# A change to a kernel

A Trainium2 kernel in Tile. Each change is traced through the code before it is run; then its result is given, and at the end why.

## The inputs

From the reference program:

~~~python
D_MODEL = 1024
BATCH = 1
SEQ = 1024
DEPTH = 2
N_MIXERS = 2
EXPAND = 2
D_INNER = EXPAND * D_MODEL
A_CHUNK = 128
A_GROUPS = 8
A_GROUP_DIM = D_INNER // A_GROUPS
B_HEADDIM = 64
B_HEADS = D_INNER // B_HEADDIM
B_GROUPS = 8
B_HEADS_PER_GROUP = B_HEADS // B_GROUPS
B_STATE = 128
B_CONV = 4
B_CHUNK = 128
B_GN = B_GROUPS * B_STATE
B_CONV_DIM = D_INNER + 2 * B_GN
B_IN_DIM = D_INNER + B_CONV_DIM + B_HEADS
N_A_LAYERS = (DEPTH + 1) // N_MIXERS
N_B_LAYERS = DEPTH // N_MIXERS
NORM_EPS = 1e-6
LN_EPS = 1e-5
kernel_name = "hybrid_sgu_ssd_interleaved"
_drawn_inputs = setup_inputs
def setup_inputs(seed: int = 0) -> dict:
    key = jax.random.key(seed)
    ks = jax.random.split(key, 20)
    f32 = jnp.float32
    nA, nB = N_A_LAYERS, N_B_LAYERS
    x = jax.random.normal(ks[0], (BATCH, SEQ, D_MODEL), f32)
    norm_w = 1.0 + 0.02 * jax.random.normal(ks[1], (DEPTH, D_MODEL), f32)
    final_norm_w = 1.0 + 0.02 * jax.random.normal(ks[2], (D_MODEL,), f32)
    a_w_in = jax.random.normal(ks[3], (nA, D_MODEL, 3 * D_INNER), f32) * D_MODEL ** -0.5
    a_ln_w = 1.0 + 0.02 * jax.random.normal(ks[4], (nA, D_INNER), f32)
    a_ln_b = 0.02 * jax.random.normal(ks[5], (nA, D_INNER), f32)
    a_w_s = jax.random.normal(ks[6], (nA, A_GROUPS, A_CHUNK, A_CHUNK), f32) * A_CHUNK ** -0.5
    a_b_s = 1.0 + 0.1 * jax.random.normal(ks[7], (nA, A_GROUPS, A_CHUNK), f32)
    a_w_out = jax.random.normal(ks[8], (nA, D_INNER, D_MODEL), f32) * D_INNER ** -0.5
    b_w_in = jax.random.normal(ks[9], (nB, D_MODEL, B_IN_DIM), f32) * D_MODEL ** -0.5
    b_conv_w = jax.random.normal(ks[10], (nB, B_CONV, B_CONV_DIM), f32) * B_CONV ** -0.5
    b_conv_b = 0.02 * jax.random.normal(ks[11], (nB, B_CONV_DIM), f32)
    dt0 = jnp.exp(jax.random.uniform(ks[12], (nB, B_HEADS), f32, np.log(1e-3), np.log(1e-1)))
    b_dt_bias = dt0 + jnp.log(-jnp.expm1(-dt0))
    b_a_log = jnp.log(jax.random.uniform(ks[13], (nB, B_HEADS), f32, 1.0, 16.0))
    b_d_skip = 1.0 + 0.1 * jax.random.normal(ks[14], (nB, B_HEADS), f32)
    b_norm_w = 1.0 + 0.02 * jax.random.normal(ks[15], (nB, D_INNER), f32)
    b_w_out = jax.random.normal(ks[16], (nB, D_INNER, D_MODEL), f32) * D_INNER ** -0.5
    return {"x": x, "norm_w": norm_w, "final_norm_w": final_norm_w,
            "a_w_in": a_w_in, "a_ln_w": a_ln_w, "a_ln_b": a_ln_b, "a_w_s": a_w_s, "a_b_s": a_b_s,
            "a_w_out": a_w_out,
            "b_w_in": b_w_in, "b_conv_w": b_conv_w, "b_conv_b": b_conv_b, "b_dt_bias": b_dt_bias,
            "b_a_log": b_a_log, "b_d_skip": b_d_skip, "b_norm_w": b_norm_w, "b_w_out": b_w_out}
def setup_inputs(seed=0):
    import zlib
    import numpy as np
    out = dict(_drawn_inputs(seed))
    spreads = {}
    factors = {'final_norm_w': 2.783,
     'a_ln_w': 7.191,
     'a_ln_b': 6.761,
     'b_conv_b': 3.19,
     'b_norm_w': 4.342}
    for name, (base, spread) in spreads.items():
        noise = np.random.default_rng([zlib.crc32(name.encode()), seed]).standard_normal(out[name].shape)
        drawn = base * np.exp(spread * noise) if base else spread * noise
        out[name] = __import__('jax').numpy.asarray(drawn.astype(out[name].dtype))
    for name, factor in factors.items():
        out[name] = (out[name] * factor).astype(out[name].dtype)
    return out
~~~

## The kernel

This version passes the check below. Parts that the changes do not touch are left out, as marked.

~~~python
from contextlib import ExitStack, nullcontext
import concourse.bass as bass
import concourse.tile as tile
from concourse import mybir
from concourse.masks import make_identity
from concourse._compat import with_exitstack
F32 = mybir.dt.float32
F32R = mybir.dt.float32r
AF = mybir.ActivationFunctionType
ALU = mybir.AluOpType
PSUM = bass.MemoryType.PSUM
DRAM = bass.MemoryType.DRAM
P = 128
T = 1024
D = 1024
DI = 2048
NT = T // P
KD = D // P
KI = DI // P
G = 8
# ... lines 21 to 45 left out
):
# ... lines 47 to 50 left out
    b_w_in, b_w_out = b_w_in[0], b_w_out[0]
    cst = ctx.enter_context(tc.tile_pool(name="cst", bufs=1))
    sb = ctx.enter_context(tc.tile_pool(name="sb", bufs=1))
# ... lines 54 to 56 left out
    dr = ctx.enter_context(tc.tile_pool(name="dr", bufs=1, space=DRAM))
    def s8(shape, name, dt=F32):
        return sb.tile(shape, dt, name=name, tag="s8", bufs=16)
    def q4(shape, name):
        return sb.tile(shape, F32, name=name, tag="q4", bufs=6)
    def k2(shape, name, dt=F32):
        return sb.tile(shape, dt, name=name, tag="k2", bufs=3)
    def k1(shape, name):
        return sb.tile(shape, F32, name=name, tag="k1", bufs=3)
    def tiny(shape, name):
        return sb.tile(shape, F32, name=name, tag="tiny", bufs=8)
    def wr(shape, name="wr"):
        return sb.tile(shape, F32, name=name, tag="wr", bufs=4)
    def wh(shape):
        return sb.tile(shape, F32R, name="wh", tag="wh", bufs=3)
    def wl(shape):
        return sb.tile(shape, F32R, name="wl", tag="wl", bufs=3)
    def acc(name):
        return ps[0].tile([P, 512], F32, name=name, tag="acc", bufs=6)
    def acc2(name):
        return ps[0].tile([P, 2, 512], F32, name=name, tag="acc2", bufs=2)
    n_sm = [2]
    def sm(name):
        return ps[0].tile([P, 512], F32, name=name, tag="sm", bufs=n_sm[0])
# ... lines 81 to 84 left out
    def split(hi, lo, src, eng=None, sign=1.0):
# ... lines 86 to 89 left out
        return (eng or nc.vector).tensor_tensor(out=lo, in0=src, in1=hi.bitcast(F32), op=ALU.subtract)
    def load_raw(srcs, kt):
        raw = wr([P, kt, sum(s.shape[1] for s in srcs)])
# ... lines 93 to 98 left out
    def load_w(srcs, kt):
        raw = load_raw(srcs, kt)
        hi, lo = wh(raw.shape), wl(raw.shape)
        split(hi, lo, raw)
        return hi, lo
    def mm3(o, l, r, start, stop, more=False):
        kw = dict(skip_group_check=more)
        nc.tensor.matmul(out=o, lhsT=l[0], rhs=r[0], start=start, stop=False, **kw)
        nc.tensor.matmul(out=o, lhsT=l[0], rhs=r[1], start=False, stop=False, **kw)
        nc.tensor.matmul(out=o, lhsT=l[1], rhs=r[0], start=False, stop=stop, **kw)
# ... lines 109 to 121 left out
    def rsqrt(dst, src, scale, eps, n, rows=P):
# ... lines 123 to 130 left out
    nc.gpsimd.affine_select(out=mask, in_=ones, pattern=[[1, P]], compare_op=ALU.is_ge,
                            fill=0.0, base=0, channel_multiplier=-1)
# ... lines 133 to 139 left out
    class Block:
        def __init__(self, H, W, token_major, done, eng=nc.vector, cols=256):
# ... lines 142 to 144 left out
        def load(self, kh, j):
            self.b[kh, j] = load_raw(self.W(kh, j), 4)
# ... lines 147 to 156 left out
        def prep(self, n, lo=None):
            b, TT = self.b, self.eng.tensor_tensor
            if n in (4, 6):
                self.sums()
            if n == 4:
                TT(out=b[1, 0], in0=b[1, 0], in1=self.t2, op=ALU.subtract)
            if n == 7:
                TT(out=b[0, 1], in0=b[1, 1], in1=b[0, 1], op=ALU.subtract)
            src = {1: b[0, 0], 2: b[1, 0], 4: b[1, 0], 7: b[0, 1], 3: b[1, 1]}.get(n)
            if src is None:
                src = self.t1 if n == 5 else self.t2
            h_, l_ = wh([P, 4, self.cols]), wl([P, 4, self.cols])
            split(h_, l_, src, lo)
            self.Y[n] = (h_, l_)
# ... lines 171 to 225 left out
    def v_block(gp):
        def done(name, i, a, b):
# ... lines 228 to 239 left out
        def W(kh, j):
# ... lines 241 to 244 left out
    def head():
        blk = v_block(0)
        V, S, G = nc.vector, nc.scalar, nc.gpsimd
        TTv, TTg = V.tensor_tensor, G.tensor_tensor
        rows, F, TP, ss, rs = {}, {}, {}, {}, {}
# ... lines 250 to 282 left out
        def lo(name, t, src):
            h_, l_ = part(name, t)
# ... lines 285 to 287 left out
        def yhi(n, src, eng=S.copy):
            blk.Y[n] = (wh([P, 4, 256]), wl([P, 4, 256]))
            eng(out=blk.Y[n][0], in_=src)
        def ylo(n, src, eng=TTv):
            eng(out=blk.Y[n][1], in0=src, in1=blk.Y[n][0].bitcast(F32), op=ALU.subtract)
        def again(t):
            h_, l_ = part("A12", t)
# ... lines 295 to 301 left out
        def s4(t, eng=TTg):
# ... lines 303 to 313 left out
        for kh, j in ((0, 0), (1, 0), (0, 1), (1, 1)):
# ... lines 315 to 392 left out
        for kh, j in ((0, 0), (1, 0), (0, 1), (1, 1)):
# ... lines 394 to 422 left out
    bnw = lambda c, th: par[:, (160, 208)[th] + c:(161, 209)[th] + c]
    convb = lambda c: par[:, 176 + c:177 + c]
    for gp in range(G // 2):
# ... lines 426 to 429 left out
        if gp == 1:
            ws = q4([P, G, P], "ws")
            nc.sync.dma_start(out=ws, in_=a_w_s[0].rearrange("g t s -> t g s"))
            nc.gpsimd.affine_select(out=ws, in_=ws, pattern=[[0, G], [-1, P]], compare_op=ALU.is_ge,
                                    fill=0.0, base=0, channel_multiplier=1)
# ... lines 435 to 437 left out
            addb_d = dr.tile([P, G, 2, P], F32, name="addb_d")
            for h in range(2):
                tp = sm("tp")
# ... lines 441 to 445 left out
                tp = sm("tp")
                nc.tensor.matmul(out=tp, lhsT=ones, rhs=wc, start=True, stop=True)
                ab = q4([P, 4, 2, P], "ab")
# ... lines 449 to 460 left out
    for g in range(G):
        v = s8([P, NT, 256], "v")
# ... lines 463 to 470 left out
        y = s8([P, 2, T], "y")
        def done_zu(name, i, a, b):
# ... lines 473 to 475 left out
            if j == 0:
# ... lines 477 to 479 left out
                nc.scalar.activation(ym, a, AF.Silu)
# ... lines 481 to 483 left out
        Block(HS, lambda kh, j: [a_w_in[kh * 512:(kh + 1) * 512, j * DI + g * 256:j * DI + (g + 1) * 256]],
              False, done_zu).run(behind={6: normalize})
        for m in range(2):
            c = g * 2 + m
            for th in range(2):
                mx = sm("mx")
# ... lines 490 to 498 left out
        yd = dr.tile([P, 2, T], F32, name=f"y_d{g}")
        y_d.append(yd)
        nc.gpsimd.dma_start(out=yd, in_=y)
    class Out:
        ORDER = (1, 7, 2, 6, 4, 5, 3)
        def __init__(self, src, w, scale, res, accs, keep, ran):
# ... lines 505 to 511 stand in the diff
            return self.half(th, nb)[tt]
        def load_a(self, i, kh, c):
            if c % 2 == 0:
                self.A[i, kh, c // 2] = s8([P, 4, 512], "ya")
            raw = self.a(i, kh, c)
            g = 4 * kh + c
            src = self.src[g][:, :, i * 512:(i + 1) * 512]
# ... lines 519 to 525 stand in the diff
        def load_b(self, kh, nb, q):
            t = self.B[kh, nb, q] = s8([P, 4, 512], "wb")
            nc.sync.dma_start(out=t, in_=self.wv(kh, nb, q))
        def b12_plus(self, kh, q):
            t = self.B[0, 1, q]
            nc.scalar.mul(t, t, -1.0)
            nc.gpsimd.dma_start(out=t, in_=self.wv(kh, kh, q), accum_op=ALU.add)
        def a(self, i, kh, c):
            return self.A[i, kh, c // 2][:, 2 * (c % 2):2 * (c % 2) + 2, :]
        def b(self, kh, nb, c):
            return self.B[kh, nb, c // 2][:, 2 * (c % 2):2 * (c % 2) + 2, :]
        def prep(self, n, c):
            if (n, c) in self.ops:
                return
            self.fetch(n, c)
# ... lines 541 to 546 stand in the diff
            split(xh, xl, x, sign=-1.0 if n == 6 else 1.0)
# ... lines 548 to 553 stand in the diff
            elif n == 7:
                if c == 0:
                    self.b12_plus(1, 1)
                self.add(B(0, 0, c), y)
            elif n == 2:
                nc.scalar.mul(y, y, -1.0)
        def add(self, dst, src):
            nc.gpsimd.dma_start(out=dst, in_=src, accum_op=ALU.add)
# ... lines 562 to 567 stand in the diff
                self.add(A(0, 1, c), A(0, 0, c))
            elif n == 4:
                if c % 2 == 0:
                    self.b12_plus(0, c // 2)
                self.add(A(1, 0, c), A(1, 1, c))
        def fetch(self, n, c):
            need = {1: (("a", 0, 0), ("b", 0, 0), ("b", 0, 1)), 11: (("a", 0, 0), ("b", 0, 0)),
                    2: (("a", 0, 1), ("b", 1, 0)), 22: (("a", 1, 1),), 4: (("b12", 0, 1),),
                    5: (("b", 1, 1),)}.get(n, ())
            if n in ((4,) if self.scale is None else (1, 11)):
                need += ("a", 1, 0),
            for kind, i, k in need:
                at = kind, i, k, c if kind == "a" else c // 2
                if at not in self.had:
                    self.had.add(at)
                    (self.load_a if kind == "a" else self.load_b)(*at[1:])
        def product(self, n, hook=None):
            if n in (1, 2, 5):
                self.acc[n] = self.accs(n)
            if n == 4:
                t = s8([P, 4, 512], "u")
# ... lines 589 to 594 left out
            for c in range(4):
                self.prep(n, c)
                at = seq.index((n, c)) + 1
                if at < len(seq) and seq[at][0] in self.ran:
                    self.prep(*seq[at])
# ... lines 600 to 602 left out
                X, Y = self.ops.pop((n, c))
                for i in range(4):
                    for k in range(2):
                        mm3(o[i], [m[:, k, i * P:(i + 1) * P] for m in X], [m[:, k, :] for m in Y],
# ... lines 607 to 616 left out
                    yield
        def prep_last(self, c):
            if c % 2 == 0:
                self.Y3.append((s8([P, 4, 512], "yh", F32R), s8([P, 4, 512], "yl", F32R)))
            s_ = slice(2 * (c % 2), 2 * (c % 2) + 2)
            split(self.Y3[-1][0][:, s_], self.Y3[-1][1][:, s_], self.b(1, 1, c))
        def prep_unit(self, i, eng=None):
            h_, l_ = wh([P, 8, P]), wl([P, 8, P])
            for q in range(2):
                s_ = slice(4 * q, 4 * q + 4)
                split(h_[:, s_], l_[:, s_], self.A[0, 1, q][:, :, i * P:(i + 1) * P], eng)
            self.ops[3, i] = h_, l_
        def last_mm(self, i):
            o = self.acc[3] = self.acc[5]
            Yh, Yl = zip(*self.Y3)
            if (3, i) not in self.ops:
                self.prep_unit(i)
            X = self.ops.pop((3, i))
# ... lines 635 to 637 left out
        def post(self, n, i):
# ... lines 639 to 653 left out
            if n in (2, 4, 5, 3):
                th, nb = {2: (0, 0), 4: (1, 0), 5: (1, 1), 3: (0, 1)}[n]
                r = self.row(th, i, nb)
                self.soon(n, i, lambda: nc.vector.tensor_tensor(out=r, in0=a, in1=r, op=ALU.add))
                self.soon(n, i + 1, lambda: self.square(th, i, nb))
        def flush(self):
            while self.late:
                self.late.pop(0)()
        def soon(self, n, i, f):
            if i < 3 or n in (5, 3):
                f()
            else:
                self.late.append(f)
        def square(self, th, tt, nb):
# ... lines 668 to 671 left out
            nc.scalar.activation(junk, self.row(th, tt, nb), AF.Square, accum_out=ss[:, nb:nb + 1])
            if nb == 0:
# ... lines 674 to 684 left out
        def rstd_b(self, th, tt):
            ss = self.ss.pop((th, tt))
            rsqrt_b(ss[:, 3:4], ss[:, 2:3], self.guess.pop((th, tt)), 1)
            return ss[:, 3:4]
    h1_d = [dr.tile([P, D], F32, name=f"h1_d{t}") for t in range(NT)]
    ao = Out(y_d, a_w_out, None, lambda t, nb: xr[t][:, nb * 512:(nb + 1) * 512],
             lambda n: [f("ao") for f in {1: (acc, acc, acc, acc), 2: (acc, acc, sm, sm), 5: (sm, sm, acc, acc)}[n]],
             True, Out.ORDER)
    H2 = {}
    nwb = q4([P, D], "nwb")
    nc.sync.dma_start(out=nwb, in_=norm_w[1, :].partition_broadcast(P))
    f01_d = dr.tile([P, 4, 512], F32, name="f01_d")
    def store_h1(th, tt, nb):
        nc.scalar.dma_start(out=h1_d[th * 4 + tt][:, nb * 512:(nb + 1) * 512], in_=ao.row(th, tt, nb))
    def hook_a(n, c):
        if n == 7:
            ao.fetch(2, c), ao.fetch(22, c)
        elif n in (2, 6, 4):
            if n > 2:
                ao.fetch({6: 4, 4: 5}[n], c)
            ao.sums(n, c)
    for n in (1, 7, 2, 6, 4):
        for _ in ao.product(n, hook_a):
            pass
# ... lines 709 to 718 left out
    for f in range(2):
        nc.sync.dma_start(out=dsk[f * 64:(f + 1) * 64, :], in_=dskv[f].partition_broadcast(64))
    nA = hv[:, 2:3]
    nc.scalar.activation(nA, hv[:, 1:2], AF.Exp)
    nc.vector.tensor_scalar(nA, nA, -1.0, None, ALU.mult)
    c0 = DI + DI + 2048
# ... lines 725 to 731 stand in the diff
            if u is not None:
# ... lines 733 to 744 stand in the diff
        w1 = k2([P, 8, 64], "wdt", F32R)
        split(w1[:, :, 0:32], w1[:, :, 32:64], raw)
        nc.vector.tensor_tensor(out=raw[:, 4:8], in0=raw[:, 4:8], in1=raw[:, 0:4], op=ALU.subtract)
        w0 = sb.tile([P, 4, 64], F32R, name="wdt", tag="k1", bufs=3)
        split(w0[:, :, 0:32], w0[:, :, 32:64], raw[:, 4:8])
        return [w1[:, 0:4], w0], [w1[:, 0:4], w1[:, 4:8]]
    def dt_mm(th, w):
        pd = sm("pd")
        for kh in range(2):
            X = H2[(("S1", "A22"), ("A11", "A12"))[th][kh]]
# ... lines 755 to 759 left out
    def dt_post(th, pd):
        part = k2([32, 512], "part")
        nc.scalar.copy(out=part, in_=pd[32:64, :])
        nc.vector.tensor_tensor(out=part, in0=pd[0:32, :], in1=part, op=ALU.add)
        for j in range(2):
# ... lines 765 to 771 stand in the diff
        TTv, TTg = V.tensor_tensor, Gp.tensor_tensor
        blk = zb[0]
        nrm, F, TP, S3, st = {}, {}, {}, {}, {}
        def norm(th, tt, rs):
            row = nrm[th, tt] = q4([P, D], "nrm")
            for nb in (0, 1) if th else (1, 0):
                cl = slice(nb * 512, (nb + 1) * 512)
                V.scalar_tensor_tensor(row[:, cl], ao.row(th, tt, nb), rs, nwb[:, cl], ALU.mult, ALU.mult)
        def tr(th, tt):
            tp = [acc("tp") for _ in range(2)]
# ... lines 782 to 786 left out
        def part(name, tt):
            return [m[:, :, tt * P:(tt + 1) * P] for m in H2[name]]
        def hi(name, tt, src):
            S.copy(out=part(name, tt)[0], in_=src)
        def lo(name, tt, src):
            h_, l_ = part(name, tt)
            TTv(out=l_, in0=src, in1=h_.bitcast(F32), op=ALU.subtract)
        def first(tt):
            if tt == 0:
                H2.update(new_H(("A11", "A12")))
            if tt % 2 == 0:
                st["f"] = s8([P, 2, 2, 4, P], "f")
            F[1, tt] = st["f"][:, tt % 2]
# ... lines 800 to 803 left out
        def second(tt):
            if tt == 0:
                H2.update(new_H(("A22", "S1", "S2", "S3", "S4")))
# ... lines 807 to 827 left out
        def rs(tt):
            return ao.rstd_b(0, tt)
        for n, _ in enumerate(ao.product(5)):
# ... lines 831 to 834 left out
        for kh, j in ((0, 0), (1, 0), (0, 1), (1, 1)):
            blk.load(kh, j)
# ... lines 837 to 882 left out
        blk.eng = V
        blk.prep(4)
        blk.eng = Gp
# ... lines 886 to 911 left out
        for kh, j in ((0, 0), (1, 0), (0, 1), (1, 1)):
# ... lines 913 to 934 left out
    V = nc.vector
# ... lines 936 to 977 left out
        for i, src in enumerate((dt, dte, cs)):
# ... lines 979 to 983 left out
        tok_of.update(tok=tok, decb=decb)
# ... lines 985 to 990 left out
    def conv_ops(dst, src, ch, halo=None):
# ... lines 992 to 1000 left out
    def xbc_block(kind, gs):
        held, halos = {}, {}
# ... lines 1003 to 1006 left out
        def W(kh, j):
            return [b_w_in[kh * 512:(kh + 1) * 512, c:c + n] for c, n in cols(j)]
        def out(th, i, j, src, halo=None):
            if kind == "x":
                g, m, c = gs[j], i, cols(j)[0][0] + i * P
            else:
                g, m, c = gs[i], 2 + j, cols(j)[i][0]
            dst = k2([P, 512], "xc")
            for op in conv_ops(dst, src, (c - DI) // P, halo):
                op()
            nc.scalar.activation(dst, dst, AF.Silu)
            nc.scalar.dma_start(out=xbc_d[g][:, th, m, :], in_=dst)
        def done(name, i, a, u):
# ... lines 1020 to 1034 left out
        b.wide = True
        return b
    def rest_a21():
        raw = s8([P, 4, 512], "f01")
# ... lines 1039 to 1042 left out
    sts = [{} for _ in range(G)]
    queue = []
    def drain(n=1):
        for _ in range(min(n, len(queue))):
            for f in queue.pop(0):
                f()
    def projections():
        seq = [(g, kind) for g in plain for kind in ("x", "bc")]
        raw, W = {}, {}
# ... lines 1052 to 1054 left out
        def load(i, kh):
            if i < len(seq):
                c = cols(*seq[i])
                r = slice(kh * 512, (kh + 1) * 512)
                raw[i, kh] = load_raw([b_w_in[r, c[0]:c[0] + 256]] if seq[i][1] == "x" else
                                      [b_w_in[r, k:k + P] for k in c], 4)
        def prep(i, kh):
            if i < len(seq):
                W[i, kh] = wh([P, 4, 256]), wl([P, 4, 256])
                split(*W[i, kh], raw.pop((i, kh)), nc.gpsimd if i else V)
                load(i + 1, kh)
        def push(g, kind, m, a):
            if m == 0:
                sts[g][kind] = s8([P, 2, T], kind)
            ops = conv_ops(sts[g][kind][:, m, :], a.rearrange("p a b -> p (a b)"), (cols(g, kind)[m] - DI) // P)
            n = len(queue)
            ops = [[o] for o in ops]
            if queue:
                queue[-1] += ops.pop(0)
            queue.extend(ops)
            if m == 1:
                queue.append([lambda: nc.scalar.activation(sts[g][kind], sts[g][kind], AF.Silu)])
            return len(queue) - n
        for kh in range(2):
            load(0, kh)
        yield
        for kh in range(2):
            prep(0, kh)
        yield
        last = 0
        for i, (g, kind) in enumerate(seq):
            for m in range(2):
                drain(len(queue) - last)
                ab = acc2("ab")
                for kh in range(2):
                    for th in range(2):
                        for k in range(4):
                            mm3(ab[:, th, :], [w[:, k, m * P:(m + 1) * P] for w in W[i, kh]],
                                [h_[:, k, :] for h_ in H2[f"A{2 - th}{kh + 1}"]], kh == 0 and k == 0,
                                kh == 1 and k == 3)
                            if (kh, th, k) == (1, 1, 3):
                                last = push(g, kind, m, ab)
                            if k % 2:
                                yield
                    if (m, kh) == (0, 1):
                        prep(i + 1, 0)
                    elif (m, kh) == (1, 0):
                        prep(i + 1, 1)
    pj = projections()
    for gs in (SPILT[:2], SPILT[2:]):
        for g in gs:
            xbc_d[g] = dr.tile([P, 2, 4, 512], F32, name=f"xbc_d{g}")
        xbc_block("x", gs).run(unit=convolve)
        if gs[0]:
            zb[3].eng = nc.gpsimd
            zb[3].run(unit=convolve, lo=nc.gpsimd)
        xbc_block("bc", gs).run(behind={6: rest_a21, 5: lambda: next(pj)} if gs[0] else {},
                                unit=convolve)
    next(pj)
    while len(todo) > LEFT:
        convolve()
    new_psum("ps_b")
# ... lines 1117 to 1135 stand in the diff
    def prefetch(g, th):
        st = sts[g]
        if g in xbc_d:
# ... lines 1139 to 1146 stand in the diff
                    out=ze[f * 64:(f + 1) * 64, 2 + pt].rearrange("p (c l) -> p c l", c=4),
                    in_=ecs_d[4 * th:4 * th + 4, 4 * g + 2 * pt + f, :].partition_broadcast(64))
    class Scan:
# ... lines 1150 to 1166 stand in the diff
            src = cs_d[c, 4 * self.g:4 * self.g + 4, :].rearrange("h l -> (h l)")
            nc.sync.dma_start(out=t.rearrange("p h l -> p (h l)"), in_=src.partition_broadcast(P))
        def pe_a(self, c):
            tp = self.tp[c] = sm("tp")
            for i, m in enumerate((0, 1, 2)):
                nc.tensor.transpose(out=tp[:, i * P:(i + 1) * P], in_=self.x(m, c), identity=ident)
            nc.tensor.matmul(out=tp[:, 384:512], lhsT=self.x(2, c), rhs=self.x(3, c), start=True, stop=True)
        def decay(self, c):
            wl = self.wl[c]
            for j in range(4):
                nc.scalar.activation(wl[:, j, :], wl[:, j, :], AF.Relu, scale=-1.0,
                                     bias=tokc(2, c, self.g)[:, j:j + 1])
            nc.scalar.activation(wl, wl, AF.Exp, scale=-1.0)
        def tokens(self, c):
            g, tp = self.g, self.tp.pop(c)
            w = self.cw[c] = q4([P, 1024], "cw")
            xdt, xdw = (w[:, i * 256:(i + 1) * 256].rearrange("p (h d) -> p h d", h=4) for i in range(2))
            V.tensor_tensor(out=xdt, in0=tp[:, 0:256].rearrange("p (h d) -> p h d", h=4),
                            in1=tokc(0, c, g).unsqueeze(2).broadcast_to([P, 4, 64]), op=ALU.mult)
            V.tensor_tensor(out=w[:, 640:768], in0=tp[:, 384:512], in1=mask, op=ALU.mult)
            if c < 7:
                nc.scalar.copy(out=w[:, 512:640], in_=tp[:, 256:384])
                nc.gpsimd.tensor_tensor(out=xdw, in0=xdt,
                                        in1=tokc(1, c, g).unsqueeze(2).broadcast_to([P, 4, 64]), op=ALU.mult)
        def weights(self, c):
            wl = self.wl[c]
            V.tensor_tensor(out=wl, in0=wl, in1=self.cw[c][:, 640:768].unsqueeze(1).broadcast_to([P, 4, P]),
                            op=ALU.mult)
        def pe_b(self, c):
            w, wl = self.cw[c], self.wl.pop(c)
            yy = sm("yy")
            for j in range(4):
                pt, f = j // 2, j % 2
                nc.tensor.matmul(out=yy[f * 64:(f + 1) * 64, pt * P:(pt + 1) * P], lhsT=w[:, j * 64:(j + 1) * 64],
                                 rhs=wl[:, j, :], start=True, stop=True)
            if c > 0:
                for pt in range(2):
                    nc.tensor.matmul(out=yy[:, 256 + pt * P:384 + pt * P],
                                     lhsT=self.state[c - 1][:, pt * P:(pt + 1) * P], rhs=self.x(3, c),
                                     start=True, stop=True)
            sp = None
            if c < 7:
                sp = sm("sp")
                nc.tensor.matmul(out=sp[:, 0:256], lhsT=w[:, 512:640], rhs=w[:, 256:512], start=True, stop=True)
            self.ps[c] = yy, sp
        def carry(self, c):
            if 0 < c < 7:
                s_ = self.state[c] = k1([P, 256], "state")
                db = tok_of["decb"][:, c * NH + 4 * self.g:c * NH + 4 * self.g + 4]
                self.eng.tensor_tensor(out=s_.rearrange("p (h d) -> p h d", h=4),
                                       in0=self.state[c - 1].rearrange("p (h d) -> p h d", h=4),
                                       in1=db.unsqueeze(2).broadcast_to([P, 4, 64]), op=ALU.mult)
        def update(self, c):
            if c == 0:
                self.state[0] = k1([P, 256], "state")
                V.tensor_copy(out=self.state[0], in_=self.ps[0][1][:, 0:256])
            elif c < 7:
                V.tensor_tensor(out=self.state[c], in0=self.ps[c][1][:, 0:256], in1=self.state[c], op=ALU.add)
        def out(self, c):
            yy, t2 = self.ps.pop(c)[0], self.cw[c][:, 768:1024].rearrange("p (m l) -> p m l", m=2)
            if c > 0:
                t1 = k1([P, 2, P], "t1")
                V.tensor_tensor(out=t1, in0=yy[:, 256:512].rearrange("p (m l) -> p m l", m=2),
                                in1=self.st["ze", c // 4][:, 2:4, c % 4 * P:c % 4 * P + P], op=ALU.mult)
            for pt in range(2):
                V.scalar_tensor_tensor(t2[:, pt, :], self.x(pt, c), dsk[:, 2 * self.g + pt:2 * self.g + pt + 1],
                                       yy[:, pt * P:(pt + 1) * P], ALU.mult, ALU.add)
            if c > 0:
                self.eng.tensor_tensor(out=t2, in0=t2, in1=t1, op=ALU.add)
        def gate(self, c):
            t2 = self.cw.pop(c)[:, 768:1024].rearrange("p (m l) -> p m l", m=2)
            return self.eng.tensor_tensor(out=self.z(c), in0=self.z(c), in1=t2, op=ALU.mult)
# ... lines 1239 to 1251 stand in the diff
                                     rhs=self.sq[:, m, h * 256:(h + 1) * 256], start=m == 0, stop=m == n - 1)
            self.sr = sb.tile([P, 256], F32, name="srow", tag="k1", bufs=3)
            for h in range(2):
                nc.scalar.copy(out=self.sr[h * 64:h * 64 + 1], in_=pr[h * 64:h * 64 + 1, 0:256])
        def sum_c(self, th):
            nc.sync.dma_start(out=ss_d[self.g, th * 512:(th + 1) * 512].rearrange("(h t) -> h t", h=2),
                              in_=self.sr[0:65:64])
    def group_rstd(g, t0, n):
        c = n // P
        sv = tiny([P, 8], "sv")[:, 0:c]
        nc.sync.dma_start(out=sv, in_=ss_d[g, t0:t0 + n].rearrange("(p c) -> p c", c=c))
        behind = lambda i: nullcontext() if i is None else tc.issue_after(i.ins)
        got = []
        def guess(after=None):
            with behind(after):
                nc.vector.tensor_scalar(sv, sv, 1.0 / 256, NORM_EPS, ALU.mult, ALU.add)
                got.append(rsqrt_a(sv, c))
        def tail(after=None, queue=nc.gpsimd):
            rv = tiny([P, 8], "rvv")[:, 0:c]
            with behind(after):
# ... lines 1272 to 1306 stand in the diff
                ran[0] += 1
        def at(f, n, *a):
            if 0 <= n < N:
                g, c = chunks[n]
                if g not in scan:
                    scan[g] = Scan(g, nc.gpsimd)
                getattr(scan[g], f)(c, *a)
        prefetch(0, 0)
        project(AHEAD // 2 + 1)
        while todo:
            convolve()
        for n in range(2):
            at("load", n)
        drain(1)
        for n in range(2):
            at("decay", n)
        drain(len(queue))
        at("pe_a", 0), at("tokens", 0), at("weights", 0)
        drain(len(queue))
        project(AHEAD)
# ... lines 1327 to 1335 stand in the diff
            if n > 0:
                at("weights", n + 1)
            at("decay", n + 2)
            at("carry", n + 1)
            at("tokens", n + 2)
            at("gate", n)
            drain()
# ... lines 1343 to 1349 stand in the diff
                elif c % 4 == 1:
                    sc.sum_a()
                elif c % 4 == 2:
                    sc.sum_b()
                else:
                    sc.sum_c(th)
            if g > 0:
                if c == 4:
                    rs[g] = group_rstd(g - 1, 0, T)
                elif c == 6:
                    rs[g][0]()
                elif c == 7:
# ... lines 1362 to 1409 stand in the diff
        nc.sync.dma_start(out=outr[th * 4 + tt][:, 0:512], in_=l)
        nc.vector.scalar_tensor_tensor(r, r, rs, fnwb[:, 512:], ALU.mult, ALU.mult)
        nc.sync.dma_start(out=outr[th * 4 + tt][:, 512:], in_=r)
    def weigh_left(th):
        for tt in range(4):
# ... lines 1415 to 1441 stand in the diff
            if (n, c) == (2, 0):
                bo.fetch(2, 2)
                rs7.extend(group_rstd(G - 1, 512, 512))
                rs7[0]()
                bo.fetch(22, 0)
            elif (n, c) == (2, 1):
                bo.fetch(2, 3)
                rs7[1](None, nc.scalar)
                bo.fetch(22, 1)
                bo.sums(2, 0)
            elif (n, c) == (2, 2):
                bo.fetch(22, 2)
                bo.sums(2, 1)
            elif (n, c) == (2, 3):
                bo.fetch(22, 3)
                bo.sums(2, 2)
            elif n in (6, 4):
                if (n, c) == (6, 0):
                    bo.sums(2, 3)
                if c % 2:
                    bo.fetch({6: 4, 4: 5}[n], c - 1)
                bo.sums(n, c)
                if (n, c) == (6, 2):
                    weigh_left(0)
            elif n == 5:
                bo.prep_last(c)
                if c == 1:
# ... lines 1469 to 1474 stand in the diff
                pass
        bo.prep_unit(1)
        r1 = bo.rstd_half(1)
        for tt in range(4):
            bo.last_mm(tt)
            if 0 < tt < 3:
                bo.prep_unit(tt + 1)
            if tt:
                bo.post(3, tt - 1)
                bo.rstd_a(0, tt - 1)
            finish_b(1, tt, r1[:, tt:tt + 1])
            if tt:
                finish_b(0, tt - 1, bo.rstd_b(0, tt - 1))
        bo.post(3, 3)
        bo.rstd_a(0, 3)
        finish_b(0, 3, bo.rstd_b(0, 3))
    fnwb = q4([P, D], "fnwb")
    nc.sync.dma_start(out=fnwb, in_=final_norm_w.partition_broadcast(P))
    with tc.manual_schedule():
        into_end()
_INS = ['x', 'norm_w', 'final_norm_w', 'a_w_in', 'a_ln_w', 'a_ln_b', 'a_w_s', 'a_b_s', 'a_w_out', 'b_w_in',
        'b_conv_w', 'b_conv_b', 'b_dt_bias', 'b_a_log', 'b_d_skip', 'b_norm_w', 'b_w_out']
_OUTS = [((1, 1024, 1024), 'float32')]
def kernel(**inputs):
# ... lines 1499 to 1501 left out
    from concourse import mybir as _mybir
    from concourse.bass_utils import run_bass_kernel_spmd as _run
    nc = _bacc.Bacc("TRN2", target_bir_lowering=False, num_devices=1)
    arrays, args = {}, []
    for name in _INS:
        a = _np.ascontiguousarray(inputs[name])
        arrays[f"in_{name}_dram"] = a
        args.append(nc.dram_tensor(f"in_{name}_dram", a.shape, _mybir.dt.from_np(a.dtype), kind="ExternalInput").ap())
    for i, (shape, dtype) in enumerate(_OUTS):
        dt = _mybir.dt.from_np(_np.dtype(dtype))
        args.append(nc.dram_tensor(f"out_{i}_dram", shape, dt, kind="ExternalOutput").ap())
# ... lines 1513 to 1517 left out
~~~

## The check

Each version is built for the chip and then run in the instruction-level simulator with its race detector on. The run must end, and the outputs must be finite and agree with the reference within bounds. A version can fail by a data race, a semaphore race, a deadlock, NaN or inf, wrong values, a read of memory that it has not written, or a refusal by the build. The simulator fills memory that was never written with NaN and refuses most reads of bytes that still belong to an earlier tile. Tile gives a tile its slot at its first write; tiles of one tag take their slots in the order in which the code first writes them, while other ready work may be reordered; a deadlock over slots is found when the kernel is built.

## Change 1, to the kernel above

~~~diff
--- before.py
+++ after.py
@@ -505,7 +505,7 @@
             self.src, self.w, self.scale, self.res, self.accs, self.keep = src, w, scale, res, accs, keep
             self.ran, self.had, self.late = ran, set(), []
             self.A, self.B, self.ops, self.acc, self.u, self.ss, self.guess = {}, {}, {}, {}, {}, {}, {}
-            self.Y3 = []
+            self.Y3, self.raw = [], {}
         def half(self, th, nb):
             return self.u[{(0, 0): "u1", (0, 1): "u2", (1, 0): "c21", (1, 1): "u3"}[th, nb]]
         def row(self, th, tt, nb):
@@ -519,7 +519,10 @@
             if self.scale is None:
                 nc.sync.dma_start(out=raw, in_=src)
             else:
-                self.scale(raw, src, g, i)
+                self.raw[i, kh, c] = self.scale(raw, src, g, i)
+        def ready(self, *at):
+            if at in self.raw:
+                self.raw.pop(at)()
         def wv(self, kh, nb, q):
             r = kh * 1024 + q * 512
             return self.w[r:r + 512, nb * 512:(nb + 1) * 512].rearrange("(k p) n -> p k n", p=P)
@@ -541,6 +544,7 @@
             A, B = self.a, self.b
             (i, j), (k, l) = {1: ((0, 0), (0, 0)), 7: ((0, 0), (0, 1)), 2: ((0, 1), (1, 0)),
                               6: ((0, 0), (0, 0)), 4: ((1, 1), (1, 0)), 5: ((1, 0), (0, 1))}[n]
+            self.ready(i, j, c)
             x, y = A(i, j, c), B(k, l, c)
             xh, xl = (sb.tile([P, 2, 512], F32R, name=m, tag="wr", bufs=4) for m in ("xh", "xl"))
             yh, yl = wh([P, 2, 512]), wl([P, 2, 512])
@@ -548,6 +552,7 @@
             split(yh, yl, y)
             self.ops[n, c] = (xh, xl), (yh, yl)
             if n == 1:
+                self.ready(1, 0, c)
                 self.add(x, self.src[c][:, :, 512:1024] if self.scale is None else A(1, 0, c))
                 if c == 2:
                     self.b12_plus(1, 0)
@@ -562,6 +567,7 @@
         def sums(self, n, c):
             A, B = self.a, self.b
             if n == 2:
+                self.ready(1, 1, c)
                 self.add(A(0, 0, c), A(1, 1, c))
             elif n == 6:
                 self.add(B(1, 0, c), B(0, 0, c))
@@ -725,7 +731,6 @@
     dtr = cst.tile([P, 256], F32, name="dtr")
     z_d = [dr.tile([P, 2, T], F32, name=f"z_d{g}") for g in range(G)]
     def z_block(b, eng=nc.vector):
-        wide = 256 if b < 3 else 128
         def done(name, i, a, u):
             th, j = 2 - int(name[1]), int(name[2]) - 1
             zt = k2([P, 512], "zt")
@@ -733,12 +738,11 @@
                 nc.vector.tensor_tensor(out=zt, in0=a, in1=u, op=ALU.add)
                 a = zt
             nc.scalar.activation(zt, a, AF.Silu)
-            g, m = (2 * b + j, i) if b < 3 else (6, j)
-            nc.gpsimd.dma_start(out=z_d[g][:, m, th * 512:(th + 1) * 512], in_=zt)
+            nc.gpsimd.dma_start(out=z_d[2 * b + j][:, i, th * 512:(th + 1) * 512], in_=zt)
         def W(kh, j):
-            c = 512 * b + j * wide
-            return [b_w_in[kh * 512:(kh + 1) * 512, c:c + wide]]
-        return Block(H2, W, False, done, eng, wide)
+            c = 512 * b + j * 256
+            return [b_w_in[kh * 512:(kh + 1) * 512, c:c + 256]]
+        return Block(H2, W, False, done, eng)
     def dt_load():
         raw = wr([P, 8, 32])
         nc.sync.dma_start(out=raw, in_=b_w_in[:, c0:c0 + 32].rearrange("(k p) n -> p k n", p=P))
@@ -765,7 +769,7 @@
             q = th * 2 + j
             nc.scalar.activation(dtr[q * 32:(q + 1) * 32, :], part[:, j * 256:(j + 1) * 256], AF.Identity,
                                  bias=hv[0:32, 0:1])
-    SPILT, AHEAD, LEFT = (0, 1, 3, 5), 16, 4
+    SPILT, AHEAD, LEFT, LAST, FIRST = (0, 1, 3, 5), 16, 4, 53, 26
     zb = [z_block(b) for b in range(4)]
     def into_b():
         V, S, Gp = nc.vector, nc.scalar, nc.gpsimd
@@ -1117,19 +1121,6 @@
     def tokc(v, c, g):
         q, j = c // 2, c % 2
         return tok_of["tok"][:, v, j, q * 32 + 4 * g:q * 32 + 4 * g + 4]
-    def z_last(Z):
-        c = (G - 1) * 256
-        W = [load_w([b_w_in[kh * 512:(kh + 1) * 512, c:c + 256]], 4) for kh in range(2)]
-        for th in range(2):
-            az = acc2("az")
-            for kh in range(2):
-                for m in range(2):
-                    for k in range(4):
-                        mm3(az[:, m, :], [w[:, k, m * P:(m + 1) * P] for w in W[kh]],
-                            [h_[:, k, :] for h_ in H2[f"A{2 - th}{kh + 1}"]], kh == 0 and k == 0, kh == 1 and k == 3)
-                    if (kh, m) == (1, 1):
-                        nc.scalar.activation(Z[:, :, th * 512:(th + 1) * 512], az, AF.Silu)
-                    yield
     gd = []
     ss_d = dr.tile([G, T], F32, name="ss_d")
     rs_d = dr.tile([G, T], F32, name="rs_d")
@@ -1139,8 +1130,7 @@
             t = st["xbc", th] = s8([P, 4, 512], "xbc")
             nc.sync.dma_start(out=t, in_=xbc_d[g][:, th])
         ze = st["ze", th] = s8([P, 4, 512], "ze")
-        if g < G - 1:
-            nc.sync.dma_start(out=ze[:, 0:2], in_=z_d[g][:, :, th * 512:(th + 1) * 512])
+        nc.sync.dma_start(out=ze[:, 0:2], in_=z_d[g][:, :, th * 512:(th + 1) * 512])
         for f in range(2):
             for pt in range(2):
                 nc.sync.dma_start(
@@ -1150,17 +1140,12 @@
         def __init__(self, g, eng):
             self.g, self.st, self.eng = g, sts[g], eng
             self.wl, self.tp, self.cw, self.ps, self.state = {}, {}, {}, {}, {}
-            if g < G - 1:
-                gd.append(dr.tile([P, 2, T], F32, name=f"g_d{g}"))
-            else:
-                gd.append(self.st["Z"])
+            gd.append(dr.tile([P, 2, T], F32, name=f"g_d{g}"))
         def x(self, m, c):
             if self.g in xbc_d:
                 return self.st["xbc", c // 4][:, m, c % 4 * P:c % 4 * P + P]
             return self.st["x" if m < 2 else "bc"][:, m % 2, c * P:(c + 1) * P]
         def z(self, c, n=1):
-            if self.g == G - 1:
-                return self.st["Z"][:, :, c * P:(c + n) * P]
             return self.st["ze", c // 4][:, 0:2, c % 4 * P:(c % 4 + n) * P]
         def load(self, c):
             t = self.wl[c] = k2([P, 4, P], "wl")
@@ -1239,13 +1224,11 @@
         def squares(self, th):
             sq = self.sq = q4([P, 2, 512], "gsq")
             nc.scalar.activation(sq, self.z(4 * th, 4), AF.Square)
-            if self.g < G - 1:
-                nc.sync.dma_start(out=gd[self.g][:, :, th * 512:(th + 1) * 512], in_=self.z(4 * th, 4))
+            nc.sync.dma_start(out=gd[self.g][:, :, th * 512:(th + 1) * 512], in_=self.z(4 * th, 4))
         def sum_a(self):
             nc.gpsimd.tensor_tensor(out=self.sq[:, 0, :], in0=self.sq[:, 0, :], in1=self.sq[:, 1, :], op=ALU.add)
-        def sum_b(self):
+        def sum_b(self, n=1):
             pr = sm("pr")
-            n = 1 if self.g < G - 1 else 2
             for m in range(n):
                 for h in range(2):
                     nc.tensor.matmul(out=pr[h * 64:h * 64 + 1, 0:256], lhsT=ones[:, 0:1],
@@ -1272,35 +1255,55 @@
                 rsqrt_b(rv, sv, got[0], c)
             queue.dma_start(out=rs_d[g, t0:t0 + n].rearrange("(p c) -> p c", c=c), in_=rv)
         return guess, tail
-    def last_steps():
-        sc = Scan(G - 1, V)
-        def a(c):
-            sc.load(c), sc.pe_a(c), sc.decay(c), sc.tokens(c), sc.weights(c)
-        a(0)
-        yield
-        for c in range(8):
-            if c < 7:
-                a(c + 1)
-                yield
-            sc.pe_b(c), sc.carry(c), sc.update(c), sc.out(c)
-            last = sc.gate(c)
-            if c == 1:
-                prefetch(G - 1, 1)
-                rs = group_rstd(G - 2, 0, T)
-            if c in (2, 3):
-                rs[c - 2](last)
-            if c % 4 == 3:
-                sc.squares(c // 4), sc.sum_b(), sc.sum_c(c // 4)
-            if c == 3:
-                half = group_rstd(G - 1, 0, 512)
-            if c in (4, 5):
-                half[c - 4](last)
+    rbs = {}
+    def weights(g, th):
+        if (g, th) not in rbs:
+            n = 2 - g % 2 if g < G - 2 else 1
+            t = q4([P, 2, 512], "rb")
+            nc.sync.dma_start(out=t[:, 0:n], in_=rs_d[g:g + n, th * 512:(th + 1) * 512].partition_broadcast(P))
+            for k in range(n):
+                rbs[g + k, th] = t[:, k]
+        return rbs[g, th]
+    def gscale(raw, src, g, th):
+        rb = weights(g, th)
+        nc.sync.dma_start(out=raw, in_=src)
+        def scale():
+            for m in range(2):
+                V.scalar_tensor_tensor(raw[:, m, :], raw[:, m, :], bnw(2 * g + m, th), rb, ALU.mult, ALU.mult)
+        return scale
+    outr = out.rearrange("(c p) d -> c p d", p=P)
+    def accs_b(n):
+        if n == 1:
+            return [t[:, i, :] for t in [acc2("bo") for _ in range(2)] for i in range(2)]
+        return [sm("bo") for _ in range(4)]
+    bo = Out(gd, b_w_out, gscale, lambda t, nb: h1_d[t][:, nb * 512:(nb + 1) * 512], accs_b, False, (1, 7, 2))
+    def bo_first():
+        yield from bo.product(1, lambda n, c: bo.fetch(1, min(c + 2, 3)))
+        for n, _ in enumerate(bo.product(7)):
+            if n in (4, 8, 12):
+                bo.fetch(2, n // 4 - 1)
             yield
     def scans():
-        chunks = [(g, c) for g in range(G - 1) for c in range(8)]
+        chunks = [(g, c) for g in range(G) for c in range(8)]
         N = len(chunks)
-        scan, rs, ran = {}, {}, [0]
+        scan, rs, ran = {}, {}, [0, 0]
         total = 32 * len(plain)
+        first = bo_first()
+        def fill(n, f):
+            upto = min(total, AHEAD + (total - AHEAD) * (n + f) / LAST)
+            if ran[0] < total - 4 <= upto:
+                project(total - 4)
+                for c in range(2):
+                    bo.fetch(1, c)
+            if ran[0] < total <= upto:
+                project(total)
+                bo.prep(1, 0)
+            project(upto)
+            if ran[0] == total:
+                drain(2)
+            while ran[1] < FIRST * (n + f - LAST - 1) / (N - LAST - 1):
+                next(first)
+                ran[1] += 1
         def project(upto):
             while ran[0] < upto:
                 next(pj, None)
@@ -1327,9 +1330,8 @@
         at("pe_a", 1), at("tokens", 1), at("weights", 1)
         at("load", 2)
         for n, (g, c) in enumerate(chunks):
-            want = lambda f: AHEAD + (total - AHEAD) * (n + f) // N
             at("pe_b", n)
-            project(want(.5))
+            fill(n, .5)
             at("pe_a", n + 2)
             at("update", n)
             at("out", n)
@@ -1343,7 +1345,17 @@
             at("load", n + 3)
             p = g if c >= 4 else g - 1
             th = 0 if c >= 4 else 1
-            if p >= 0:
+            if n >= N - 4:
+                sc = scan[G - 1]
+                if c == 4:
+                    sc.squares(0), sc.sum_a()
+                elif c == 5:
+                    sc.sum_b(), sc.sum_c(0)
+                elif c == 6:
+                    half = group_rstd(G - 1, 0, 512)
+                else:
+                    half[0](), half[1]()
+            elif p >= 0:
                 sc = scan[p]
                 if c % 4 == 0:
                     sc.squares(th)
@@ -1362,48 +1374,14 @@
                     rs[g][1](None, nc.sync)
             if c == 0:
                 prefetch(g, 1)
-            if c == 4:
+            if c == 4 and g < G - 1:
                 prefetch(g + 1, 0)
-            project(want(1))
-        project(total)
-        sc = scan[G - 2]
-        drain(len(queue))
-        sc.squares(1), sc.sum_a(), sc.sum_b(), sc.sum_c(1)
-    def interleave(a, na, b, nb):
-        ia = 0
-        for i in range(nb):
-            next(b, None)
-            while ia * nb < (i + 1) * na:
-                next(a, None)
-                ia += 1
-        for _ in b:
-            pass
-        for _ in a:
-            pass
+            fill(n, 1)
+        sc = scan[G - 1]
+        sc.squares(1), sc.sum_b(2), sc.sum_c(1)
+        return first
     with tc.manual_schedule():
-        scans()
-    rbs = {}
-    def weights(g, th):
-        if (g, th) not in rbs:
-            n = min(2 - g % 2, G - 1 - g) or 1
-            t = q4([P, 2, 512], "rb")
-            nc.sync.dma_start(out=t[:, 0:n], in_=rs_d[g:g + n, th * 512:(th + 1) * 512].partition_broadcast(P))
-            for k in range(n):
-                rbs[g + k, th] = t[:, k]
-        return rbs[g, th]
-    def gscale(raw, src, g, th):
-        rb = weights(g, th)
-        if g < G - 1:
-            nc.sync.dma_start(out=raw, in_=src)
-            src = raw
-        for m in range(2):
-            V.scalar_tensor_tensor(raw[:, m, :], src[:, m, :], bnw(2 * g + m, th), rb, ALU.mult, ALU.mult)
-    outr = out.rearrange("(c p) d -> c p d", p=P)
-    def accs_b(n):
-        if n == 1:
-            return [t[:, i, :] for t in [acc2("bo") for _ in range(2)] for i in range(2)]
-        return [sm("bo") for _ in range(4)]
-    bo = Out(gd, b_w_out, gscale, lambda t, nb: h1_d[t][:, nb * 512:(nb + 1) * 512], accs_b, False, (1, 7, 2))
+        first = scans()
     def finish_b(th, tt, rs):
         l, r = bo.row(th, tt, 0), bo.row(th, tt, 1)
         nc.scalar.activation(l, l, AF.Identity, scale=rs)
@@ -1415,27 +1393,6 @@
             r = bo.row(th, tt, 0)
             last = nc.vector.tensor_tensor(out=r, in0=r, in1=fnwb[:, 0:512], op=ALU.mult)
         return last
-    def bo_first():
-        yield from bo.product(1)
-        for n, _ in enumerate(bo.product(7)):
-            if n in (4, 8, 12):
-                bo.fetch(2, n // 4 - 1)
-            yield
-    NZ = 3
-    prev = sts[G - 1]
-    prev["Z"] = s8([P, 2, T], "Z")
-    zl = z_last(prev["Z"])
-    last_ssd = last_steps()
-    for _ in range(NZ):
-        next(zl)
-    for c in range(2):
-        bo.fetch(11, c)
-    for _ in range(8 - NZ):
-        next(last_ssd)
-        next(zl)
-    for _ in zl:
-        pass
-    interleave(last_ssd, 9 + NZ, bo_first(), 32)
     def into_end():
         rs7 = []
         def hook(n, c):
@@ -1469,6 +1426,8 @@
                     weigh_left(1)
                 if c == 3:
                     bo.prep_unit(0)
+        for _ in first:
+            pass
         bo.ran = Out.ORDER
         for n in (2, 6, 4, 5):
             for _ in bo.product(n, hook):
~~~

### Trace

1. The diff in order.
   - `Out` gains `self.raw`. `load_a` stores a closure, and `ready` runs it in `prep` and `sums`.
   - `z_block` loses its 128-column case, so `zb[3]` fills `z_d[6]` and `z_d[7]`.
   - `LAST, FIRST = 53, 26` are added. `z_last` and the SBUF tile `Z` go, and `prefetch`, `Scan` and `squares` treat group 7 like the rest, through `ze` and `gd`.
   - `sum_b` takes `n`.
   - `last_steps` and `interleave` go. `weights`, `gscale`, `accs_b`, `bo` and `bo_first` move above `scans`.
   - `scans` covers 64 chunks and weaves in projections and `bo_first` through `fill`. `into_end` exhausts `first`.
   - Tags touched: s8, q4, k2, k1, wr, wh, wl, tiny, acc2, sm.

2. Does every read of an `A` tile follow its deferred scale? The key stored is `self.raw[i, kh, c]`, and `ready(i, j, c)` uses the same order.
   - Product 1 readies (0,0,c) before the split and (1,0,c) before `self.add(x, ... A(1, 0, c))`.
   - Product 2 readies (0,1,c). `sums(2, c)` readies (1,1,c) before adding it into A(0,0,c).
   - Products 6, 4 and 5 read tiles already readied. A(1,1,3) is readied by `bo.sums(2, 3)` at hook (6,0), and product 4 comes later.
   - For `ao`, `scale` is None and the dictionary stays empty.
   - The operands are SBUF fp32 on VectorE, with a [P, 1] scalar. Closed.

3. Who writes `z_d[7]`? With b=3, `W` reads columns 1536 + j*256, up to 2048, and `done` writes `z_d[6 + j][:, i, ...]` for i 0 and 1. `zb[3].run` precedes `scans`, and the first read is `prefetch(7, 0)` at chunk 52. The 256-wide path is that of `zb[0]`. How often `unit=convolve` then fires is in lines left out; the remainder is absorbed by `while len(todo) > LEFT` and `while todo`.

4. Run `fill`. The four plain groups (2, 4, 6, 7) give total = 128.
   - At n+f = 51.5, upto = 16 + 112*51.5/53 = 124.8, so `project(124)` runs and then `bo.fetch(1, 0)` and `(1, 1)`.
   - At 53, upto is exactly 128, and `prep(1, 0)` follows.
   - Later `min(total, ...)` holds ran[0] at 128, so `drain(2)` keeps firing.
   - `first` starts at 54.5 (1.3 gives two steps), has 16 steps by about 60.2 and 26 at 64. No step is taken beyond the generator's 32.

5. Are the group-7 convolutions issued before `pe_a(56)`, at n=54? The drains between the last projection and that call are 2 at 52 (f=1), 2+1+2 in 53 and 2 in 54, which is nine. What remains is the last push with its Silu, plus perhaps a tail of m=0. The m=1 products span almost four chunks, which also drain. The length of `conv_ops` is left out. A four-tap convolution of about four operations fits, since the first merges with the previous entry. The same drains issue the readers of both `acc2` tiles before product 1 takes those banks, so no release lies behind the matmul that needs it.

6. Could s8's 16 slots form a cycle?
   - At yield 124 the m=1, kh=0 matmuls are done, so A11 and A21 are dead. Two remaining H blocks, hi and lo, hold 4.
   - Then, beside `tk`, which `decay`, `tokens` and `carry` still read, x6, bc6, x7, bc7, ze6_0 and ze6_1 make 10, and the fetch adds two A and two B tiles: 14.
   - At n=52 `squares(0)` issues the last reads of ze6_0 before `prefetch(7, 0)`: still 14. After chunk 52 the H tiles are dead: 10 beside `tk`.
   - `fetch(1, 2)` at 54.5 adds four: 14 beside `tk`. At n=56 `squares(1)` of group 6 precedes `prefetch(7, 1)`, and x6 and bc6 are dead.
   - Step 21, near 62.1, adds A[0,1,0] and B[1,0,0] with ze7_0 gone: 8 + x7, bc7, ze7_1 + 2 = 13, leaving three for the u tiles in the omitted part of `product`.
   The count stays within 16.

7. q4 has 6 slots. After the first fetch two `rb` tiles live, for (0,0) and (0,1). At n=53, `tokens(55)` makes cw 53, 54 and 55 live; with `gsq` from n=52 that is 3+2+1 = 6, exactly full, and `gate(53)` releases one. At 54.5 `prep(1, 1)` issues the scales of group 1 before the loop reaches the hook position, so the old pair ends before the pair for group 2 begins. `sum_b` at n=54 has not run yet, and the count is cw 54, 55 + gsq + new pair = 5. `tokens(56)` raises it to 6, and `gate(54)` lowers it. From n=56 the same pattern repeats with the second pair, which dies at `prep(1, 3)`. In the tail `fnwb` adds one to at most a few `rb`. Closed, though tight.

8. wr takes two tiles per prep, two preps live, 4 of 4. The last projection weights were split at i=6, so no raw remains. wh and wl hold W[7,0] and W[7,1] until yield 128, and `prep(1, 0)` follows `project(total)`. Three slots suffice.

9. Does any weight read precede its `rs_d` write?
   - `weights(0, th)` and `weights(2, th)` read groups 0 to 3, whose tails ran by g=4, c=7.
   - `weights(4, 0)` reads 4 and 5; group 5's tail is at n=55, and the read is at step 21, near n=62.
   - `weights(6, 0)` takes one row, at step 29 in `into_end`, after `rs[7][1]` at n=63.
   - Row 7 first half: `sum_c(0)` at c=5, `group_rstd` at c=6, both closures at c=7; the read is at hook (2,1).
   - Row 7 second half: `rs7[1]` runs in hook (2,1) before `fetch(22, 3)`.
   Data follows the same pattern: `gd[6]` half 1 is stored at n=56 and `gd[7]` half 1 before `scans` returns.

10. Group 7's sums: the first half does `sum_a`, then `sum_b` with n=1. The second skips `sum_a` and passes n=2, so both m slices accumulate. Its two open groups write partitions 0 and 64. The Trainium skill's PSUM page makes the zero region per bank and quadrant, so neither start clears the other's bits.

11. PSUM: product 1 takes the acc2 pair, and product 7 allocates no `sm` tile because `self.accs(n)` is called only for 1, 2 and 5. Product 2's four `sm` come after `sum_b(2)` and its copies. For groups 0 to 5 the scan's `sm` order is unchanged. The tiny tag gains one `half` overlapping one `rs[7]`. The allocations inside `rsqrt_a` are left out, but two short chains fit eight slots plausibly.

12. Weighing: no read precedes its producer, and the slot counts stay at or below the limits. The riskiest new access is the early start of `bo` against q4 and s8 while group 7 still runs; it is closed by `project(total - 4)` before the fetch and by the scales in `prep(1, 1)`. Residual doubt lies in the omitted `conv_ops` and `product` lines. The expectation is that the version holds.

Verdict before the run: it passes the check (chance of passing: 77 in 100).

### Result

The version passed the check. It also gave the right result on a Trainium2 chip.

## Why change 1 passed

A near version deadlocked:

~~~text
DeadlockException: Deadlock detected!
Tile bo_11442 (needed by I-11517, InstMatmult from kernel.py::106) is waiting for a slot of tag 'acc2' of pool 'ps_b' (bufs=2); all of that tag's slots are held by ab_11164, bo_11441.
Tile wl_11559 (needed by I-11560, InstDMACopy from kernel.py::1153) is waiting for a slot of tag 'k2' of pool 'sb' (bufs=3); all of that tag's slots are held by wl_11351, wl_11429, wl_11506.
If the tiles on a line above must be live at the same time, raise bufs= for their tag or give some of them another tag.
  line 1470, in kernel: with _tile.TileContext(nc) as tc:
~~~

From that version to this one:

~~~diff
--- before.py
+++ after.py
@@ -1300,4 +1300,6 @@
                 bo.prep(1, 0)
             project(upto)
+            if ran[0] == total:
+                drain(2)
             while ran[1] < FIRST * (n + f - LAST - 1) / (N - LAST - 1):
                 next(first)
~~~

The easiest place to break is the handover of PSUM tag `acc2` (`bufs=2`) from the last projection to product 1. `push` reads the last `ab` only through entries in `queue`. Its final call comes as `project(total)` reaches 128, at n=52 with f=1. `first` starts at 54.5, since `FIRST * (n + f - LAST - 1)` is 0 at 54. Product 1 then asks for both `acc2` tiles, and each takes its slot at its own first matmul.

Without the two added lines, only the loop's one `drain()` in chunk 53 comes before that first step. The blocked matmul, I-11517, is numbered after wl_11506, and the two bo tiles lie between wl_11429 and wl_11506, so it is likely the third step, at 55. The `drain()` of chunk 54 had then run too, which makes two entries in all. The near version's message shows the effect: tile bo_11442, needed by an `InstMatmult`, waits while ab_11164 and bo_11441 hold the slots. The remaining readers of `ab` are likely issued after `at("tokens", n + 2)`, which needs `pe_a` matmuls queued behind the blocked one. That closes the cycle. The waiting `wl` load is likely a consequence, because `pe_b`, which frees `wl`, stands behind the same matmul.

`if ran[0] == total: drain(2)` issues two entries per `fill`. With the loop's own drain, up to nine entries go out before the first `next(first)`: 2 at n=52 with f=1, 2+1+2 in chunk 53, 2 in chunk 54. The rule that decides is in the message: a tile waits until a holder of its tag's slots is released. The pass in the run agrees with the separate chip result.

The trace in hindsight. Step 5 decided it: it counts the nine drained entries before product 1's matmul and says that the readers of both `acc2` tiles go out first. The near run confirms that this is the real danger.

Step 4 is false about the early fetch. At n+f = 51 the bound is 123.8, and `while ran[0] < upto` brings `ran[0]` to 124, so at 51.5 the test `ran[0] < total - 4 <= upto` fails and that branch never runs. The first fetch comes inside `bo.prep(1, 0)` at 53, after `project(total)`, and `(1, 1)` is fetched by its own `prep`. Step 6's 14 at yield 124 is therefore 10, beside `tk`, and step 12's reliance on `project(total - 4)` falls away; the later fetch only lowers the early pressure. Step 4's "16 steps by about 60.2" is loose: `fill` runs at half steps, and at 60 the bound is 15.6, so the sixteenth step is taken there. The other counts recomputed here hold: the values 124.8 and 128, the s8 sums of 14 at 54.5 (beside `tk`) and 13 at step 21, and the q4 sum of 6.

Left-out lines carried step 5 (length of `conv_ops`), steps 6 and 7 (place of the hook in `product`, `new_H`) and step 11 (`rsqrt_a`, guessed to fit). The pass settles that these slots do not deadlock.

To carry over. When new matmul work takes over a PSUM tag from earlier work whose readers wait in a software queue, count the queue entries drained between the last push and the first matmul that needs the slot.
